# A change to a kernel

A Trainium2 kernel in raw Bass. Each change is traced through the code before it is run; then its result is given, and at the end why.

## The inputs

From the reference program:

~~~python
D_MODEL = 1024
BATCH = 1
SEQ = 256
DEPTH = 4
N_MIXERS = 3
Q_BLOCK = 128
RMS_EPS = 1e-6
SB_HEADS = 16
SB_HEAD_DIM = D_MODEL // SB_HEADS
S5_GROUP = 16
S5_GROUPS = D_MODEL // S5_GROUP
S5_STATE = 64
S5_DT_MIN = 1e-3
S5_DT_MAX = 1e-1
MLA_HEADS = 16
MLA_NOPE = 64
MLA_ROPE = 32
MLA_V = 64
MLA_Q_RANK = 384
MLA_KV_RANK = 256
ROPE_THETA = 10000.0
D_FF = 2816
N_EXPERTS = 8
TOP_K = 2
D_FF_EXPERT = 1408
N_SB = (DEPTH + 2) // 3
N_S5 = (DEPTH + 1) // 3
N_MLA = DEPTH // 3
N_DENSE = (DEPTH + 1) // 2
N_MOE = DEPTH // 2
kernel_name = 'hybrid_stickbreak_s5_mla_moe_trunk'
~~~

The reference program's inputs, by name, type and shape:

~~~text
x: float32 [1, 256, 1024]
norm_mix: float32 [4, 1024]
norm_ffn: float32 [4, 1024]
final_norm: float32 [1024]
sb_w_qkv: float32 [2, 1024, 3072]
sb_w_o: float32 [2, 1024, 1024]
s5_lambda_re: float32 [1, 64, 64]
s5_lambda_im: float32 [1, 64, 64]
s5_log_dt: float32 [1, 64]
s5_b_re: float32 [1, 64, 64, 16]
s5_b_im: float32 [1, 64, 64, 16]
s5_c_re: float32 [1, 64, 16, 64]
s5_c_im: float32 [1, 64, 16, 64]
s5_d: float32 [1, 1024]
s5_w_glu: float32 [1, 1024, 2048]
mla_w_in: float32 [1, 1024, 672]
mla_q_norm: float32 [1, 384]
mla_w_q_b: float32 [1, 384, 1536]
mla_kv_norm: float32 [1, 256]
mla_w_kv_b: float32 [1, 256, 2048]
mla_w_o: float32 [1, 1024, 1024]
ffn_w_gate_up: float32 [2, 1024, 5632]
ffn_w_down: float32 [2, 2816, 1024]
moe_w_router: float32 [2, 1024, 8]
moe_b_router: float32 [2, 8]
moe_w_gate_up: float32 [2, 8, 1024, 2816]
moe_w_down: float32 [2, 8, 1408, 1024]
~~~

## The kernel

This version passes the check below. Parts that the changes do not touch are left out, as marked.

~~~python
from contextlib import ExitStack
import numpy as np
import concourse.bass as bass
from concourse import mybir
F32 = mybir.dt.float32
F32R = mybir.dt.float32r
U32 = mybir.dt.uint32
I32 = mybir.dt.int32
ALU = mybir.AluOpType
ACT = mybir.ActivationFunctionType
AX = mybir.AxisListType
P = 128
# ... lines 13 to 15 left out
KC = D // P
# ... lines 17 to 31 left out
C_ID, C_POW, C_TRI, C_ONE, C_CAUSAL, C_IOTA, C_LOWER, C_ONES, C_COS, C_SIN, C_SEL = (
# ... lines 33 to 139 left out
    for p0, (name, ix, r0, nr, c0, nc_) in enumerate(pieces):
# ... lines 141 to 143 left out
def hybrid_trunk(nc, consts, gain_cols, w_all, x_in, norm_mix, norm_ffn, final_norm, lam_re_in, lam_im_in,
# ... lines 145 to 148 left out
    GU_D, GU_E = widths(FF), widths(FE)
# ... lines 150 to 152 left out
    with ExitStack() as ctx:
# ... lines 154 to 156 left out
        def sem(name):
            sems[name] = ctx.enter_context(nc.semaphore(name))
            return sems[name]
        PS = ctx.enter_context(nc.psum_tensor("PS", [P, 8, 512], F32))
# ... lines 161 to 177 left out
        ident = cst[:, C_ID:C_ID + P]
# ... lines 179 to 206 left out
        s5m = stage(("hTf", [P, KC, L], F32), ("mm", [P, 2, 2, L], F32), ("vv_", [P, 2, L], F32), ("zz", [P, 2, L], F32),
                    ("pp", [P, 2, 2, L], F32), ("y1", [P, 2, 512], F32), ("dd", [P, 2, P], F32), ("yt", [P, 2, L], F32),
                    ("sgl", [P, TT, W], F32), ("prod", [P, TT, W], F32),
                    ("pad_s5", [P, 3 * KB], F32),
                    ("decay", [P, 2, 4, L // 4], F32), ("kb", [P, 2, 4, P], F32), ("xx", [P, 2, 2, 4, L // 4], F32))
        s5g = s5m
# ... lines 213 to 259 left out
        def split3(pe, o, st, mv, start, stop):
            (sh, sl), (mh, mlw) = st, mv
            pe.matmul(o, sh, mlw, start=start, stop=False, skip_group_check=True)
            pe.matmul(o, sl, mh, start=False, stop=False, skip_group_check=True)
            return pe.matmul(o, sh, mh, start=False, stop=stop, skip_group_check=True)
# ... lines 265 to 277 left out
        def load_piece(sp, p0, de=0):
            if TAB0 <= p0 < base["moe0"]:
                sp.wait_ge(s5_o, p0 + 1 - TAB0 + KC - RAW)
# ... lines 281 to 283 left out
            src = w_all[p0] if type(de) is int else \
                w_all[bass.ds(p0 + MOE_PIECES * de, 1)].rearrange("a p n -> (a p) n")
            sp.dma_start(raw[p0 % RAW][:, 0:n], src[:, 0:n]).then_inc(raw_in[p0 % RAW], 16)
        def split_hi(act, p0, de=0):
# ... lines 288 to 294 left out
            act.activation(whi[p0 % SPL][:, 0:n], raw[p0 % RAW][:, 0:n], ACT.Copy).then_inc(hi_done, 1)
        def split_lo(dve, p0, de=0):
            if p0 >= NP:
                return
            n = psize(p0)
            dve.wait_ge(hi_done, p0 + 1 + MOE_PIECES * de)
            dve.tensor_tensor(wlo[p0 % SPL][:, 0:n], raw[p0 % RAW][:, 0:n],
                              whi[p0 % SPL][:, 0:n].bitcast(F32), ALU.subtract).then_inc(lo_done, 1)
        FIRST = psize(0) // 2
        def split_first_hi(act):
            act.wait_ge(raw_in[0], 16)
            act.activation(whi[0][:, 0:FIRST], raw[0][:, 0:FIRST], ACT.Copy).then_inc(first_hi, 1)
            act.activation(whi[0][:, FIRST:2 * FIRST], raw[0][:, FIRST:2 * FIRST], ACT.Copy).then_inc(hi_done, 1)
# ... lines 308 to 314 left out
        def piece_ready(pe, p0, de=0):
# ... lines 316 to 322 left out
        def sp_program(sp):
# ... lines 324 to 351 left out
            sp.wait_ge(s5_o, KC)
# ... lines 353 to 371 left out
        def held_back(n, count):
            return range(base[STAGES[n]] + SPL - count, base[STAGES[n]] + SPL) if 1 <= n < 8 else ()
# ... lines 374 to 391 left out
        def turn_x(pe, n, ks):
            for k in ks:
# ... lines 394 to 402 left out
                for t in range(TT):
                    i = pe.transpose(PS[:, bank, half * L + t * P:half * L + (t + 1) * P],
                                     x[:, t, k * P:(k + 1) * P], ident)
# ... lines 406 to 416 left out
        def xT_act(act, n, ks):
            for k in ks:
                act.wait_ge(nrm_tp, TP0[n] + k + 1)
                act.activation(xT[:, k, :], chunk(n, k), ACT.Copy).then_inc(nrm_hi, 1)
# ... lines 421 to 424 left out
        def rows_hi(act, n, t):
            act.wait_ge(nrm_rs, TT * n + t + 1)
            act.activation(mo["hh"][:, t, :], x[:, t, :], ACT.Copy, scale=stat[:, 2, t:t + 1]).then_inc(m_hi, 1)
# ... lines 428 to 431 left out
        def norm_act(act, n):
            if n in ROUTED:
# ... lines 434 to 441 left out
                for p0 in held_back(n, 1 if n == 3 else 2):
                    split_hi(act, p0)
                return
            if n not in WHOLE:
                if n == 0:
                    act.wait_ge(cols_in, 16)
                for k in range(KC):
                    act.wait_ge(nrm_tp, TP0[n] + k + 1)
                    act.activation(hT_hi[:, k, :], chunk(n, k), ACT.Copy, scale=gain_of(n, k)).then_inc(nrm_hi, 1)
# ... lines 451 to 455 left out
                for p0 in held_back(n, 1):
# ... lines 457 to 459 left out
            for p0 in held_back(n, 2):
# ... lines 461 to 463 left out
            for j in range(4):
                act.wait_ge(nrm_tp, TP0[n] + j + 1)
                act.activation(s5m["hTf"][:, 2 * j:2 * j + 2, :].rearrange("p k l -> p (k l)"), PS[:, j, :],
                               ACT.Copy).then_inc(nrm_hi, 1)
# ... lines 468 to 479 left out
        def norm_dve(dve, n):
# ... lines 481 to 485 left out
            if n not in WHOLE:
# ... lines 487 to 494 left out
                if n in (0, 6):
                    for t in range(TT):
                        dve.wait_ge(nrm_rs, TT * n + t + 1)
                        dve.tensor_scalar(RS_DIAG[:, t, :], ident, stat[:, 2, t:t + 1], None, ALU.mult)\
                            .then_inc(rs_diag, 1)
                for p0 in held_back(n, 2):
                    split_lo(dve, p0)
# ... lines 502 to 509 left out
            for p0 in held_back(n, 2):
                split_lo(dve, p0)
# ... lines 512 to 520 left out
            pool.wait_ge(at_k, PAIRS * (a + 1))
            pool.dma_start(gain[:], gain_src(n)).then_inc(gain_in, 16)
        def keep_warm(pe, bank, count):
            for _ in range(count):
                pe.matmul(PS[:, bank, :], ident, cst[:, C_IOTA:C_IOTA + 512], start=True, stop=True,
                          skip_group_check=True)
        WARM_BANK = (None, 7, 0, 4, 0, 7, 0, 7, None)
        def norm_pe(pe, n):
            if n == 0:
                pe.wait_ge(cst_in, 16)
                for t in range(TT):
                    pe.wait_ge(x_in_s[t], 16)
                    for k in range(KC):
                        bank = CHUNK_AT[0][k][0]
                        i = pe.transpose(PS[:, bank, t * P:(t + 1) * P], x[:, t, k * P:(k + 1) * P], ident)
                        if t == TT - 1:
# ... lines 537 to 543 stand in the diff
                return
            keep_warm(pe, WARM_BANK[n], 4)
            for t in range(TT):
                pe.wait_ge(nrm_h, TT * WHOLE[n] + t + 1)
                for k in range(KC):
                    o = (k % 2) * L + t * P
                    i = pe.transpose(PS[:, k // 2, o:o + P], h[:, t, k * P:(k + 1) * P], ident)
                    if t == TT - 1 and k % 2:
                        i.then_inc(nrm_tp, 1)
            keep_warm(pe, 7, 2)
        def hT_ready(pe, n, k=KC - 1):
            pe.wait_ge(nrm_lo, LO0[n] + k + 1)
        def late_turns(pe, n):
            for t in range(TT):
                x_ready(pe, n, t)
            turn_x(pe, n, range(KC))
# ... lines 560 to 571 left out
        def proj_dve(dve, b0, between=None):
            for i, (c0, w) in enumerate(DCOLS):
# ... lines 574 to 578 left out
                if i < len(DCOLS) - 2:
                    split_lo(dve, b0 + i + SPL)
# ... lines 581 to 642 left out
        def first_columns(pe, p, norm):
# ... lines 644 to 669 left out
            for t in range(TT):
                pe.wait_ge(rs_diag, 2 * (norm // 6) + t + 1)
                last = pe.matmul(PS[:, 0, t * P:(t + 1) * P], ones, RS_DIAG[:, t, :], start=(t == 0), stop=(t == TT - 1),
                                 skip_group_check=True)
            last.then_inc(rs_bc, 1)
        def sb_pe(pe, a, n):
# ... lines 676 to 710 left out
            def scores(i):
# ... lines 712 to 718 left out
                for j in range(2):
                    r = slice(j * HD, (j + 1) * HD)
                    z = PS[:, 2 * (i % 3) + j, :]
                    pe.matmul(z[:, 0:L], KT[r, i, 0:P], QT[r, i, 0:L], start=True, stop=False,
                              skip_group_check=True)
                    last = pe.matmul(z[:, L:L + P], KT[r, i, P:L], QT[r, i, P:L], start=False, stop=False,
                                     skip_group_check=True)
                last.then_inc(at_z, 1)
            def tails(i):
                pe.wait_ge(at_m, PAIRS * a + i + 1)
                sp = SP_[i % 2]
                for j in range(2):
                    z = PS[:, 2 * (i % 3) + j, :]
                    pe.matmul(z[:, 0:L], negtri, sp[:, j, 0:L], start=False, stop=False, skip_group_check=True)
                    pe.matmul(z[:, P:L], negone, sp[:, j, L:L + P], start=False, stop=False, skip_group_check=True)
                    last = pe.matmul(z[:, L:L + P], negtri, sp[:, j, L:L + P], start=False, stop=True,
                                     skip_group_check=True)
                last.then_inc(at_c, 1)
            def values(i):
# ... lines 738 to 743 left out
                for j in range(2):
# ... lines 745 to 747 left out
                    pe.matmul(o, VV[:, 0, c], w[:, j, 0:L], start=True, stop=False, skip_group_check=True)
                    last = pe.matmul(o[:, P:L], VV[:, 1, c], w[:, j, L:L + P], start=False, stop=True,
                                     skip_group_check=True)
# ... lines 751 to 753 left out
            for i in range(PAIRS + 2):
                if i < PAIRS:
                    scores(i)
                if i == 1:
                    keep_warm(pe, 7, 2)
# ... lines 759 to 767 left out
        def sb_act(act, a, n):
# ... lines 769 to 774 left out
            for i, (c0, w) in enumerate(DCOLS):
                act.wait_ge(w_used, b0 + 6 + i + 1)
                split_hi(act, b0 + 6 + i + SPL)
                act.activation(VV[:, 0, c0:c0 + w], PS[:, (2 * i) % 4, 0:w], ACT.Copy, scale=stat[:, 2, 0:1])\
# ... lines 779 to 782 left out
            for i in range(PAIRS + 2):
# ... lines 784 to 800 left out
                if i >= 2:
                    k = i - 2
                    act.wait_ge(at_pv, PAIRS * a + k + 1)
                    act.activation(hT_hi[:, k, :], PS[:, 6 + k % 2, 0:L], ACT.Copy).then_inc(at_oh, 1)
# ... lines 805 to 808 left out
        def sb_dve(dve, a, n):
# ... lines 810 to 816 left out
            for i, (c0, w) in enumerate(DCOLS):
# ... lines 818 to 822 left out
                split_lo(dve, b0 + i + SPL)
            for i, (c0, w) in enumerate(DCOLS):
# ... lines 825 to 828 left out
                split_lo(dve, b0 + 3 + i + SPL)
            for i, (c0, w) in enumerate(DCOLS):
# ... lines 831 to 833 left out
                split_lo(dve, b0 + 6 + i + SPL)
# ... lines 835 to 879 left out
        def dense_pe(pe, f, n):
# ... lines 881 to 913 left out
            for j in range(JD + 2):
# ... lines 915 to 920 left out
                if 1 <= j <= JD:
                    pe.wait_ge(f_mul, JD * f + j)
                    for c in range(GU_D[j - 1][1] // P):
                        for t in range(TT):
                            o = turn_at(j) + c * L + t * P
                            last = pe.transpose(psf[:, o:o + P], ff["act"][:, t, c * P:(c + 1) * P], ident)
# ... lines 927 to 950 left out
        def dense_act(act, f, n):
            b0 = base[f"dense{f}"]
            for j in range(JD + 2):
# ... lines 954 to 964 left out
                if 1 <= j <= JD:
                    m = GU_D[j - 1][1] // P * L
                    act.wait_ge(f_tp, JD * f + j)
                    act.activation(AHI[(j - 1) % 2][:, 0:m], psf[:, turn_at(j):turn_at(j) + m], ACT.Copy)\
# ... lines 969 to 975 left out
        def dense_dve(dve, f, n):
# ... lines 977 to 982 left out
            for j in range(JD):
# ... lines 984 to 987 left out
                split_lo(dve, b0 + ND["g", j] + SPL)
                if f == 0 and j >= 1:
                    s5_powers_dve(dve, j)
                if j >= 2:
                    split_lo(dve, b0 + ND["d", j - 2] + SPL)
# ... lines 993 to 1000 left out
                if j < JD - 1:
                    split_lo(dve, p + SPL)
            low_part(JD - 1)
            split_lo(dve, b0 + ND["u", JD - 1] + SPL)
            if f == 0:
                s5_taps_dve(dve, JD - 1)
            for half in range(2):
                c = slice(half * 512, half * 512 + 512)
                for t in range(TT):
                    if (half, t) == (1, TT - 1):
                        dve.wait_ge(w_used, b0 + 3 * JD)
                    else:
                        dve.wait_ge(f_down, 3 * f + 2 * half + t + 1)
                    i = dve.tensor_tensor(x[:, t, c], x[:, t, c], PS[:, 4 + 2 * t + half, :], ALU.add)
                    if half == 1:
                        i.then_inc(x_up, 1)
        s5_ld, s5_a, s5_g, s5_rows, s5_parT, s5_parE = (sem("s5_ld"), sem("s5_a"), sem("s5_g"), sem("s5_rows"),
                                                        sem("s5_parT"), sem("s5_parE"))
        s5_rd, s5_af, s5_bs = sem("s5_rd"), sem("s5_af"), [sem("s5_bs0"), sem("s5_bs1")]
# ... lines 1020 to 1029 stand in the diff
        def tab_b(c):
            return table(c)[:, T_B].rearrange("p (r q o) -> p r q o", r=4, q=2)
        def tab_w(c):
            return table(c)[:, T_W].rearrange("p (n q s) -> p n q s", n=4, q=2)
        def tab_r(c):
            return table(c)[:, T_R].rearrange("p (a l) -> p a l", a=2)
        R = setup["r_w"]
        r_dtb = setup["r_dt"][:].rearrange("t (g a) -> t g a", a=1).to_broadcast([ST, 2, SS])
        def row(i):
            return R[:, i, :]
        def row2(i):
            return R[:, i, :].rearrange("t (g p) -> t g p", g=2)
        LRDT, ANG, KK, RED, TMP, ABS, A_RE, A_IM, DEN, MAG, CO, SI, F_RE, F_IM = range(14)
        RG = [0]
        def glink(pool, ins):
            RG[0] += 1
# ... lines 1046 to 1109 left out
        def s5_par_pe(pe):
            pe.wait_ge(s5_rows, 1)
            for q, src in enumerate((MAG, CO, SI, F_RE, F_IM)):
                last = pe.transpose(PS[:, 6, q * ST:(q + 1) * ST], row(src), ident[0:ST, 0:ST])
            last.then_inc(s5_parT, 1)
        def s5_par_act(act):
            act.wait_ge(s5_parT, 1)
            act.activation(s5_par[:].rearrange("p a t -> p (a t)"), PS[:, 6, 0:5 * ST], ACT.Copy)\
# ... lines 1118 to 1175 left out
        def s5_tables_pool(pool):
# ... lines 1177 to 1219 left out
            pool.memset(s5m["decay"][:, :, :, 0:1], 0.0)
            pool.memset(s5m["kb"][:], 0.0)
            glink(pool, pool.memset(s5m["xx"][:], 0.0))
            for c in range(2):
                s5_decay_pool(pool, c).then_inc(s5_dec, 1)
        def s5_decay_pool(pool, c):
            m = s5_par[:, 0, 4 * c:4 * c + 4].rearrange("p (t a) -> p t a", a=1).to_broadcast([P, 4, L // 4 - 1])
            return pool.tensor_copy(s5m["decay"][:, c % 2, :, 1:], m)
        def s5_pool(pool):
            for c in range(2, KC):
                pool.wait_ge(s5_x, c - 1)
# ... lines 1231 to 1258 left out
        def s5_taps_dve(dve, c):
            k = [CHAIN_V[0]]
            def link(ins):
                k[0] += 1
                ins.then_inc(chain_v, 1)
                dve.wait_ge(chain_v, k[0])
            o = ff["g_out"][:, T_W].rearrange("p (n q s) -> p n q s", n=4, q=2)
            tmp, af = ff["g_tmp"][:].rearrange("p (n s) -> p n s", n=4), ff["t_af"]
            bt = ff["t_bt"][:, 0:256].rearrange("p (q a s) -> p q a s", q=2, a=1)
            dve.wait_ge(s5_af, 80 * (c + 1))
            if c >= 1:
                dve.wait_ge(s5_ww, 16 * c)
                dve.wait_ge(s5_gp, c + 1)
            b0, b1 = (bt[:, q].to_broadcast([P, 4, P]) for q in range(2))
            dve.tensor_tensor(o[:, :, 0], af[:, :, 0], b0, ALU.mult)
            link(dve.tensor_tensor(tmp, af[:, :, 1], b1, ALU.mult))
            dve.tensor_tensor(o[:, :, 1], af[:, :, 1], b0, ALU.mult)
            link(dve.tensor_tensor(o[:, :, 0], o[:, :, 0], tmp, ALU.add))
            link(dve.tensor_tensor(tmp, af[:, :, 0], b1, ALU.mult))
# ... lines 1278 to 1284 stand in the diff
                if c == 0:
                    pe.wait_ge(nrm_hi, HI0[2] + 4)
                else:
                    pe.wait_ge(s5_m, c)
                w, u = tab_w(c), by4(hTf[:, c, :])
                for q in range(2):
                    for j in range(4):
                        for r in range(4):
                            v = slice(32 * r, 32 * r + 32)
                            last = pe.matmul(PS[:, r, 64 * q:64 * q + 64], w[v, 3 - j, q, :], u[v, :, j],
                                             start=(j == 0), stop=(j == 3), skip_group_check=True)
                last.then_inc(s5_in, 1)
            def kernels(c):
                if c >= 1:
                    pe.wait_ge(s5_ke, c)
                g, b = tab_g(c), tab_b(c)
                for q in range(2):
                    for r in range(4):
                        last = pe.matmul(PS[32 * r:32 * r + 32, 6, 0:P], b[:, r, q, :],
                                         g[:, r, q, 0:4, :].rearrange("p i o -> p (i o)"), start=(q == 0), stop=(q == 1),
                                         skip_group_check=True)
                last.then_inc(s5_k, 1)
            def within(c):
                pe.wait_ge(s5_ke, c + 1)
                pe.wait_ge(s5_dd, c + 1)
                if c >= 2:
                    pe.wait_ge(s5_ge, c - 1)
                o, u = PS[:, 5 + 2 * (c % 2), 0:L], hTf[:, c, :]
                pe.matmul(o, s5m["dd"][:, c % 2, :], u, start=True, stop=False, skip_group_check=True)
                for d in range(4):
                    last = pe.matmul(by4(o)[:, :, d:4], kb[:, c % 2, d, :], by4(u)[:, :, 0:4 - d], start=False,
                                     stop=False, skip_group_check=True)
# ... lines 1317 to 1343 stand in the diff
                    within(i - 1)
                    outputs(i - 1)
            b0 = base["s5"]
            for i, (c0, w) in enumerate(DCOLS):
                for q in range(2):
                    p = b0 + 2 * i + q
                    piece_ready(pe, p)
                    if i == 2 and q == 0:
                        pe.wait_ge(s5_pr, 1)
                    wp = wpiece(p, KC, w)
                    for t in range(TT):
                        if i == 2 and q == 1 and t == 1:
                            pe.wait_ge(x_most, 1)
                            turn_x(pe, 3, range(4))
                        for k in range(KC):
                            if i == 0 and q == 0 and t == 0:
                                pe.wait_ge(s5_yl, k + 1)
                            last = split3(pe, PS[:, 4 * (i % 2) + 2 * q + t, 0:w],
                                          at((hT_hi, hT_lo), slice(None), k, slice(t * P, (t + 1) * P)),
                                          at(wp, slice(None), k, slice(None)), k == 0, k == KC - 1)
                        if i == 2 and q == 1 and t == 0:
                            last.then_inc(p_half, 1)
                    last.then_inc(w_used, 1)
        def s5_act(act):
            act.wait_ge(s5_rd, 32)
            act.wait_ge(s5_dec, 2)
            act.wait_ge(s5_gw, 16 * KC)
            act.wait_ge(s5_ww, 16 * KC)
# ... lines 1372 to 1378 stand in the diff
                        .then_inc(s5_ge, 1)
                    act.wait_ge(s5_ge, k + 1)
                    act.activation(hT_hi[:, k, :], s5m["yt"][:, k % 2, :], ACT.Copy).then_inc(s5_yh, 1)
                if i < KC:
                    if i >= 2:
                        act.wait_ge(s5_cv, i - 1)
                    act.activation(s5m["dd"][:, i % 2, :], ident, ACT.Copy, scale=dT[:, i:i + 1]).then_inc(s5_dd, 1)
                    act.wait_ge(s5_k, i + 1)
                    for r in range(4):
                        v = slice(32 * r, 32 * r + 32)
# ... lines 1389 to 1400 stand in the diff
                    act.wait_ge(x_most, 1)
                    for t in range(TT):
                        sq_most(act, 3, t)
                split_hi(act, b0 + 2 * i + SPL)
                if i >= 1:
                    act.wait_ge(s5_pr, i)
                if i == 2:
                    act.wait_ge(p_half, 1)
                    act.activation(s5g["sgl"][:, 0, 0:w], PS[:, 2, 0:w], ACT.Sigmoid).then_inc(s5_sg, 1)
                    xT_act(act, 3, (0, 2))
                    sq_last(act, 3, 0)
                    act.wait_ge(w_used, b0 + 6)
                    act.activation(s5g["sgl"][:, 1, 0:w], PS[:, 3, 0:w], ACT.Sigmoid).then_inc(s5_sg, 1)
                    break
                act.wait_ge(w_used, b0 + 2 * i + 2)
                g = 4 * (i % 2) + 2
                act.activation(s5g["sgl"][:, :, 0:w], PS[:, g:g + 2, 0:w], ACT.Sigmoid).then_inc(s5_sg, 1)
                split_hi(act, b0 + 2 * i + 1 + SPL)
        def s5_dve(dve):
# ... lines 1420 to 1424 left out
            def low(k):
                dve.wait_ge(s5_yh, k + 1)
                dve.tensor_tensor(hT_lo[:, k, :], s5m["yt"][:, k % 2, :], hT_hi[:, k, :].bitcast(F32), ALU.subtract)\
                    .then_inc(s5_yl, 1)
            mm, vv, zz, pp, xx, decay = (s5m[k] for k in ("mm", "vv_", "zz", "pp", "xx", "decay"))
# ... lines 1430 to 1432 left out
            for c in range(KC):
                rot = tab_r(c).rearrange("p a (r k) -> p a r k", r=4)
                dve.wait_ge(s5_in, c + 1)
# ... lines 1436 to 1438 left out
                last.then_inc(s5_m, 1)
                dve.wait_ge(s5_m, c + 1)
# ... lines 1441 to 1451 left out
                if c >= 2:
                    dve.wait_ge(s5_o, c - 1)
                dve.wait_ge(chain_v, n)
                now, then = slice(1, 64), slice(0, 63)
                dve.tensor_tensor(xx[:, c % 2, 0, :, now], k3(pp[:, 0, 0, :])[:, :, then], k3(pp[:, 1, 1, :])[:, :, then], ALU.add)
                dve.tensor_tensor(xx[:, c % 2, 1, :, now], k3(pp[:, 1, 0, :])[:, :, then], k3(pp[:, 0, 1, :])[:, :, then],
                                  ALU.subtract).then_inc(s5_x, 1)
# ... lines 1459 to 1465 left out
            for i, (c0, w) in enumerate(DCOLS):
                if i == 2:
                    break
                split_lo(dve, b0 + 2 * i + SPL)
                dve.wait_ge(s5_sg, i + 1)
                v = 4 * (i % 2)
                dve.tensor_tensor(s5g["prod"][:, :, 0:w], PS[:, v:v + 2, 0:w], s5g["sgl"][:, :, 0:w], ALU.mult)\
                    .then_inc(s5_pr, 1)
                dve.wait_ge(s5_pr, i + 1)
# ... lines 1475 to 1481 left out
                split_lo(dve, b0 + 2 * i + 1 + SPL)
# ... lines 1483 to 1485 left out
            for t in range(TT):
                dve.wait_ge(s5_sg, t + 3)
                dve.tensor_tensor(s5g["prod"][:, t, 0:w], PS[:, t, 0:w], s5g["sgl"][:, t, 0:w], ALU.mult).then_inc(s5_pr, 1)
                dve.wait_ge(s5_pr, t + 3)
# ... lines 1490 to 1517 left out
        def s5_loads(sp):
            for c in range(KC):
# ... lines 1520 to 1524 left out
                else:
                    sp.wait_ge(s5_o, c - RAW + 1)
# ... lines 1527 to 1529 left out
        class ExpertSems:
            def __init__(self):
                self.silu = sem("x_silu")
                self.mul = sem("x_mul")
# ... lines 1534 to 1551 left out
        ex = ExpertSems()
        JE = len(GU_E)
# ... lines 1554 to 1556 left out
        FIRST_BANKS, NEXT_BANKS = (6, 7, 4, 5), (6, 7, 1, 2)
        def moe_split(m, e, s):
            b = base[f"moe{m}"]
            return (b + MOE_PIECES * e + s, 0) if type(e) is int else (b + s, e)
        def moe_pe(pe, m, n):
# ... lines 1562 to 1567 left out
            for k in range(KC):
# ... lines 1569 to 1572 left out
                r = slice(32 * (k % 4), 32 * (k % 4) + 32)
                last = pe.matmul(PS[r, 1, 0:L], wr[:, k, :], xT[:, k, :], start=(k < 4), stop=(k >= 4),
                                 skip_group_check=True)
            last.then_inc(m_pe, 1)
            pe.wait_ge(m_dve, 3 * m + 1)
            for t in range(TT):
                last = pe.matmul(PS[:, 2, t * NE:(t + 1) * NE], mo["lgt"][:, t * P:(t + 1) * P], cst[:, C_SEL:C_SEL + NE],
                                 start=True, stop=True, skip_group_check=True)
            last.then_inc(m_pe, 1)
            keep_warm(pe, 0, 2)
            pe.wait_ge(m_dve, 3 * m + 3)
            sel = mo["sel"]
            pe.matmul(PS[:, 2, 0:2 * NE], lower, sel[:].rearrange("p t e -> p (t e)"), start=True, stop=False,
                      skip_group_check=True)
            pe.matmul(PS[:, 2, NE:2 * NE], ones, sel[:, 0, :], start=False, stop=True, skip_group_check=True)\
                .then_inc(m_pe, 1)
# ... lines 1589 to 1600 stand in the diff
                        pe.matmul(o, mo["hh"][:, t, k * P:(k + 1) * P], mv, start=(t == 0), stop=False, skip_group_check=True)
                        last = pe.matmul(o, mo["hl"][:, t, k * P:(k + 1) * P], mv, start=False, stop=(t == TT - 1),
                                         skip_group_check=True)
                    if k % 2:
                        last.then_inc(ex.gr, 1)
            def scatter():
                for q, bank in enumerate((1, 6, 7, 4)):
                    t, half = q % 2, q // 2
                    pe.wait_ge(ex.ylo, 2 * m + half + 1)
                    c = slice(half * 512, half * 512 + 512)
                    pe.matmul(PS[:, bank, :], mo["put"][:, t, :], mo["ylo"][:, c], start=True, stop=False,
                              skip_group_check=True)
                    pe.matmul(PS[:, bank, :], mo["put"][:, t, :], mo["yhi"][:, c], start=False, stop=True,
                              skip_group_check=True).then_inc(ex.sc, 1)
            def expert(e, first, last_e, par):
# ... lines 1616 to 1628 left out
                def turn(j):
                    pe.wait_ge(ex.mul, JE * g + j + 1)
                    if j >= 1:
                        pe.wait_ge(ex.alo, JE * g + j)
                    for c in range(GU_E[j][1] // P):
                        last = pe.transpose(PS[:, 3, c * P:(c + 1) * P], mo["mact"][:, c * P:(c + 1) * P], ident)
                    last.then_inc(ex.tp, 1)
                def down(j, between=None):
# ... lines 1637 to 1639 left out
                    pe.wait_ge(ex.alo, JE * g + j + 1)
                    if j == 0:
                        if last_e:
# ... lines 1643 to 1646 left out
                    for half in range(2):
                        if half == 1 and between is not None:
                            turn(between)
                        for c in range(kc):
                            s = slice(c * P, (c + 1) * P)
                            last = split3(pe, PS[:, 4 + half, :], (MHI[j % 2][:, s], MLO[j % 2][:, s]),
                                          at(wp, slice(None), c, slice(half * 512, half * 512 + 512)),
                                          j == 0 and c == 0, j == JE - 1 and c == kc - 1)
                        if last_e and j == JE - 1 and half == 0:
                            last.then_inc(ex.pt, 1)
                    last.then_inc(w_used, 1)
                gate_or_up("g", 0)
                gate_or_up("u", 0)
                if last_e:
                    pe.wait_ge(ex.yhi, g)
                    for t in range(TT):
                        last = pe.transpose(PS[:, 5, t * P:(t + 1) * P], mo["pick"][:, t, 1, :].bitcast(F32), ident)
                    last.then_inc(ex.pt, 1)
                for j in range(1, JE):
                    pe.wait_ge(ex.silu, JE * g + j)
                    gate_or_up("g", j)
                    turn(j - 1)
                    if j >= 2:
# ... lines 1670 to 1677 stand in the diff
            expert(0, True, False, 0)
            expert(1, False, False, 1)
            with pe.Fori(1, NE // 2 - 1) as pair:
                expert(2 * pair, False, False, 0)
                expert(2 * pair + 1, False, False, 1)
            expert(NE - 2, False, False, 0)
            expert(NE - 1, False, True, 1)
            scatter()
            rest_pe(pe, m)
        def moe_act(act, m, n):
            act.wait_ge(m_dve, 3 * m + 2)
            act.activation(mo["gw"][:, :, 1:2], mo["gw"][:, :, 0:1], ACT.Exp).then_inc(m_ge, 1)
            def pair_hi(e, banks):
                for q, bank in enumerate(banks):
                    act.wait_ge(ex.gr, 2 * (NE * m + e) + q + 1)
                    for i in range(2):
                        act.activation(hT_hi[:, 2 * q + i, :], PS[:, bank, i * L:(i + 1) * L], ACT.Copy,
                                       scale=gain_of(n, 2 * q + i)).then_inc(ex.ghi, 1)
            def expert(e, first, last_e, par):
# ... lines 1697 to 1703 left out
                for j in range(JE + 1):
                    if j < JE:
                        w = GU_E[j][1]
                        used("g", j)
                        if j >= 1:
                            act.wait_ge(ex.mul, JE * g + j)
                        act.activation(mo["msg"][:, 0:w], PS[:, 0, 0:w], ACT.Silu).then_inc(ex.silu, 1)
                        sp_("g", j)
                    if j == 0:
                        sp_("u", 0)
                        if last_e:
                            act.wait_ge(ex.pt, 2 * m + 1)
                            act.activation(mo["put"][:].rearrange("p t s -> p (t s)"), PS[:, 5, 0:L], ACT.Copy)\
# ... lines 1717 to 1719 left out
                    act.wait_ge(ex.tp, JE * g + j)
                    act.activation(MHI[(j - 1) % 2][:, 0:wm], PS[:, 3, 0:wm], ACT.Copy).then_inc(ex.ahi, 1)
                    if j < JE:
# ... lines 1723 to 1725 left out
                        if j == JE - 1 and par == 1 and not last_e:
                            pair_hi(e + 1, NEXT_BANKS)
                    else:
                        sp_("d", JE - 2)
                if last_e:
                    act.wait_ge(ex.pt, 2 * m + 2)
                    act.activation(mo["yhi"][:, 0:512], PS[:, 4, :], ACT.Copy).then_inc(ex.put, 1)
                used("d", JE - 1)
                if last_e:
                    act.activation(mo["yhi"][:, 512:1024], PS[:, 5, :], ACT.Copy).then_inc(ex.yhi, 1)
                else:
                    if not first:
                        act.wait_ge(ex.stored, 16 * ((NE - 1) * m + e))
                    act.activation(mo["ysb"][:], psf[:, 2048:3072], ACT.Copy).then_inc(ex.yhi, 1)
                    sp_("d", JE - 1)
            pair_hi(0, FIRST_BANKS)
# ... lines 1742 to 1749 left out
        def moe_dve(dve, m, n):
# ... lines 1751 to 1799 left out
            def pick(e):
                if type(e) is int and e == 0:
                    at_slot = lambda i, a, t: route[:, i, a, t:t + 1]
                else:
                    src = route[:, e:e + 2, 0:2, :] if type(e) is int else route[:, bass.ds(e, 2), 0:2, :]
# ... lines 1805 to 1840 left out
            def add_rows(j):
                dve.wait_ge(ex.rows, 64 * m + 32 * (j + 1))
                for t in range(TT):
                    i = dve.scalar_tensor_tensor(out=x[:, t, :], in0=YG[:, t, :], scalar=mo["gy"][:, t, j:j + 1],
                                                 in1=x[:, t, :], op0=ALU.mult, op1=ALU.add)
                i.then_inc(ex.added, 1)
                dve.wait_ge(ex.added, 2 * m + j + 1)
            def pair_lo(e, banks):
                g = NE * m + e
                for q, bank in enumerate(banks):
                    dve.wait_ge(ex.ghi, 4 * g + 2 * q + 2)
                    for k in (2 * q, 2 * q + 1):
                        dve.scalar_tensor_tensor(out=hT_lo[:, k, :], in0=PS[:, bank, (k % 2) * L:(k % 2 + 1) * L],
                                                 scalar=gain_of(n, k), in1=hT_hi[:, k, :].bitcast(F32),
                                                 op0=ALU.mult, op1=ALU.subtract).then_inc(ex.glo, 1)
            def expert(e, first, last_e, par):
                g = NE * m + e
                def sp_(kind, j):
                    p, de = moe_split(m, e, NX[kind, j])
                    split_lo(dve, p + SPL, de)
                def alo(j):
                    w = GU_E[j][1]
                    dve.wait_ge(ex.ahi, JE * g + j + 1)
                    dve.tensor_tensor(MLO[j % 2][:, 0:w], PS[:, 3, 0:w], MHI[j % 2][:, 0:w].bitcast(F32),
                                      ALU.subtract).then_inc(ex.alo, 1)
                for j in range(JE):
# ... lines 1867 to 1872 stand in the diff
                    p, de = moe_split(m, e, NX["u", j])
                    dve.wait_ge(w_used, p + 1 + MOE_PIECES * de)
                    dve.wait_ge(ex.silu, JE * g + j + 1)
                    dve.tensor_tensor(mo["mact"][:, 0:w], PS[:, 2, 0:w], mo["msg"][:, 0:w], ALU.mult)\
                        .then_inc(ex.mul, 1)
                    if j == JE - 1 and par == 1 and not last_e:
                        sp_("u", j)
                        alo(j)
                        pair_lo(e + 1, NEXT_BANKS)
# ... lines 1882 to 1895 stand in the diff
                        if half == 0:
                            dve.wait_ge(ex.put, 2 * m + 2)
                        else:
# ... lines 1899 to 1911 stand in the diff
            expert(0, True, False, 0)
            where()
            expert(1, False, False, 1)
            with dve.Fori(1, NE // 2 - 1) as pair:
                expert(2 * pair, False, False, 0)
                expert(2 * pair + 1, False, False, 1)
            expert(NE - 2, False, False, 0)
            expert(NE - 1, False, True, 1)
            xadd()
            CHAIN_V[0] = mk[0]
            dve.wait_ge(ex.xa, 4 * (m + 1))
            rest_dve(dve, m)
            for t in range(TT):
                dve.sem_inc(x_up, 1)
        def router_load(pool, m):
# ... lines 1927 to 1968 left out
        def rest_pe(pe, m):
            r = rest[m]
            with pe.If(tokens_left(pe, m)):
                pe.wait_ge(ex.xa, 4 * (m + 1))
                with pe.Fori(0, NE) as e:
                    pe.wait_ge(r.turn, 4 * e + 2)
                    for k in range(KC):
                        for t in range(TT):
                            for i, hx in enumerate((mo["hh"], mo["hl"])):
                                pe.matmul(PS[:, 6 + k // 4, (k % 4) * P:(k % 4 + 1) * P],
                                          hx[:, t, k * P:(k + 1) * P].bitcast(F32), ov["opick"][:, t, :],
                                          start=(t == 0 and i == 0), stop=(t == TT - 1 and i == 1),
                                          skip_group_check=True)
                    for t in range(TT):
                        last = pe.transpose(PS[:, 5, t * P:(t + 1) * P], ov["opick"][:, t, :], ident)
                    last.then_inc(r.moved, 1)
                    with pe.Fori(0, HB) as j:
# ... lines 1986 to 1988 left out
                        for bank, w in ((0, ov["owg"]), (2, ov["owu"])):
                            for k in range(KC):
                                last = pe.matmul(PS[:, bank, 0:P], w[:, k, :], ov["oT"][:, k, :], start=(k == 0),
                                                 stop=(k == KC - 1), skip_group_check=True)
                        last.then_inc(r.made, 1)
                        pe.wait_ge(r.act, i + 1)
                        for half in range(2):
                            last = pe.matmul(PS[:, 4 + half, :], ov["oact"][:], ov["owd"][:, half * 512:half * 512 + 512],
                                             start=True, stop=True, skip_group_check=True)
                        last.then_inc(r.made, 1)
                        pe.wait_ge(r.y, i + 2 + e)
                    for q, bank in enumerate(SCB):
                        last = pe.matmul(PS[:, bank, :], ov["oput"][:, q // 2, :], ov["oy"][:, (q % 2) * 512:(q % 2) * 512 + 512],
                                         start=True, stop=True, skip_group_check=True)
# ... lines 2003 to 2081 left out
        def mla_pe(pe):
# ... lines 2083 to 2094 left out
            keep_warm(pe, 6, 4)
            pe.wait_ge(l_cn, 1)
            for t in range(TT):
                for c in range(CN // P):
                    o = 2048 + c * L + t * P
                    pe.transpose(psf[:, o:o + P], cn[:, t, c * P:(c + 1) * P], ident)
                last = pe.transpose(PS[0:QH, 7, t * P:(t + 1) * P], cn[:, t, CN + ROPE - QH:CN + ROPE], ident)
            last.then_inc(l_tp, 1)
            keep_warm(pe, 0, 5)
            pe.wait_ge(l_lo, 1)
            for i in range(2):
# ... lines 2106 to 2146 left out
                for j in range(HG):
                    for t in range(TT):
                        last = pe.transpose(PS[0:QH, 4 + j // 2, (j % 2) * L + t * P:(j % 2) * L + (t + 1) * P],
                                            qt[:, t, j * QH:(j + 1) * QH], ident)
                    if j % 2:
                        last.then_inc(l_qt, 1)
            def scores(i):
                if i == 0:
                    keep_warm(pe, 2, 3)
# ... lines 2156 to 2161 left out
                pe.matmul(s[:, 0:P], qTm[:, i, 0:P], kTm[:, i, 0:P], start=True, stop=False, skip_group_check=True)
                pe.matmul(s[:, P:P + L], qTm[:, i, P:L], kTm[:, i, 0:L], start=False, stop=False,
                          skip_group_check=True)
                pe.matmul(s[:, 0:P], ident, causal, start=False, stop=True, skip_group_check=True)
                pe.matmul(s[:, L:L + P], ident, causal, start=False, stop=True, skip_group_check=True)\
                    .then_inc(l_s, 1)
            def turn(i):
# ... lines 2169 to 2171 left out
                for c in range(3):
                    last = pe.transpose(PS[:, 4 + i % 2, c * P:(c + 1) * P], ml[f"pb{i % 4}"][:, c * P:(c + 1) * P], ident)
                last.then_inc(l_t, 1)
            def values(i):
# ... lines 2176 to 2180 left out
                pe.matmul(PS[:, 6, o], w[:, 0:P], vm[:, 0, c], start=True, stop=True, skip_group_check=True)
                pe.matmul(PS[:, 7, o], w[:, P:2 * P], vm[:, 0, c], start=True, stop=False, skip_group_check=True)
                pe.matmul(PS[:, 7, o], w[:, 2 * P:3 * P], vm[:, 1, c], start=False, stop=True,
                          skip_group_check=True).then_inc(l_v, 1)
            def turn_out(g):
# ... lines 2186 to 2188 left out
                for c in range(2):
                    for t in range(TT):
                        last = pe.transpose(PS[:, 3, c * L + t * P:c * L + (t + 1) * P],
                                            ml["ot"][:, g % 2, t, c * P:(c + 1) * P], ident)
# ... lines 2193 to 2204 left out
        def mla_act(act):
# ... lines 2206 to 2214 left out
            for k0, k1 in ((0, 2), (2, 4), (4, 5)):
                act.activation(hT_hi[:, k0:k1, :].rearrange("p k l -> p (k l)"), psf[:, 2048 + k0 * L:2048 + k1 * L], ACT.Copy)\
                    .then_inc(l_hi, 1)
            kr = PS[NOPE:QH, 7, 0:L].rearrange("p (a l) -> p a l", a=1).to_broadcast([ROPE, HG, L])
            act.activation(kTm[NOPE:QH, 0:HG, :], kr, ACT.Copy).then_inc(l_kr, 1)
            for i in range(2):
# ... lines 2221 to 2223 left out
                act.activation(qt[:, 0, :].rearrange("p (a n) -> p a n", a=2), PS[:, 0:2, 0:384], ACT.Copy)\
# ... lines 2225 to 2227 left out
                for j in range(0, 4, 2):
                    act.activation(kTm[0:NOPE, HG * i + 2 * j:HG * i + 2 * j + 2, :],
                                   PS[0:NOPE, 4 + j, :].rearrange("p (a l) -> p a l", a=2), ACT.Copy).then_inc(l_ke, 1)
                act.wait_ge(w_used, b0 + 4 + 2 * i)
                act.activation(vm[:, 0, 512 * i:512 * i + 512], PS[:, 0, :], ACT.Copy).then_inc(l_va, 1)
                split_hi(act, b0 + 3 + 2 * i + SPL)
                for j in range(0, 4, 2):
                    act.wait_ge(l_qt, 4 * i + j + 1)
                    act.activation(qTm[:, HG * i + 2 * j:HG * i + 2 * j + 2, :],
                                   PS[0:QH, 4 + j, :].rearrange("p (a l) -> p a l", a=2), ACT.Copy).then_inc(l_qe, 1)
# ... lines 2238 to 2251 left out
        def out_hi(act, g):
            act.wait_ge(l_ot, g + 1)
            act.activation(hT_hi[:, 2 * g:2 * g + 2, :].rearrange("p k l -> p (k l)"), PS[:, 3, :], ACT.Copy)\
                .then_inc(l_oh, 1)
        def mla_dve(dve):
# ... lines 2257 to 2289 left out
            split_lo(dve, b0 + SPL)
            split_lo(dve, b0 + 1 + SPL)
# ... lines 2292 to 2304 left out
            for i in range(2):
# ... lines 2306 to 2316 left out
                split_lo(dve, b0 + 2 + 2 * i + SPL)
# ... lines 2318 to 2323 left out
                split_lo(dve, b0 + 3 + 2 * i + SPL)
# ... lines 2325 to 2394 left out
        def _(dve):
            norm_dve(dve, 0)
            for p0 in range(1, SPL):
                split_lo(dve, p0)
# ... lines 2399 to 2476 left out
~~~

## The check

Each version is built for the chip and then run in the instruction-level simulator with its race detector on. The run must end, and the outputs must be finite and agree with the reference within bounds. A version can fail by a data race, a semaphore race, a deadlock, NaN or inf, wrong values, a read of memory that it has not written, or a refusal by the build. The simulator fills memory that was never written with NaN and refuses most reads of bytes that still belong to an earlier tile.

## Change 1, to the kernel above

~~~diff
--- before.py
+++ after.py
@@ -537,7 +537,7 @@
                             i.then_inc(nrm_tp, 1)
                 return
             if n == 4:
-                keep_warm(pe, WARM_BANK[n], 4)
+                keep_warm(pe, WARM_BANK[n], 1)
                 for t in range(TT):
                     x_ready(pe, n, t)
                 turn_x(pe, n, range(KC))
@@ -1020,10 +1020,10 @@
         s5_pa, s5_gp, s5_gd, s5_dec = sem("s5_pa"), sem("s5_gp"), sem("s5_gd"), sem("s5_dec")
         s5_gw, s5_ww, s5_cn = sem("s5_gw"), sem("s5_ww"), sem("s5_cn")
         s5_tw = [sem("s5_tw0"), sem("s5_tw1")]
-        s5_in, s5_m, s5_x, s5_o, s5_y1, s5_k, s5_ke, s5_dd = (
-            sem("s5_in"), sem("s5_m"), sem("s5_x"), sem("s5_o"), sem("s5_y1"), sem("s5_k"), sem("s5_ke"), sem("s5_dd"))
-        s5_cv, s5_ac, s5_ge, s5_yh, s5_yl, s5_sg, s5_pr = (
-            sem("s5_cv"), sem("s5_ac"), sem("s5_ge"), sem("s5_yh"), sem("s5_yl"), sem("s5_sg"), sem("s5_pr"))
+        s5_in, s5_m, s5_x, s5_o, s5_k, s5_ke, s5_dd = (
+            sem("s5_in"), sem("s5_m"), sem("s5_x"), sem("s5_o"), sem("s5_k"), sem("s5_ke"), sem("s5_dd"))
+        s5_cv, s5_ge, s5_yh, s5_yl, s5_sg, s5_pr = (
+            sem("s5_cv"), sem("s5_ge"), sem("s5_yh"), sem("s5_yl"), sem("s5_sg"), sem("s5_pr"))
         T_G, T_W, T_B, T_R = slice(0, 1280), slice(1280, 2304), slice(2304, 2560), slice(2560, 3072)
         def tab_g(c):
             return table(c)[:, T_G].rearrange("p (r q i o) -> p r q i o", r=4, q=2, i=5)
@@ -1278,7 +1278,7 @@
             CHAIN_V[0] = k[0]
             dve.tensor_tensor(o[:, :, 1], o[:, :, 1], tmp, ALU.subtract).then_inc(s5_gd, 1)
         def s5_pe(pe):
-            hTf, xx, kb, y1 = s5m["hTf"], s5m["xx"], s5m["kb"], s5m["y1"]
+            hTf, xx, kb = s5m["hTf"], s5m["xx"], s5m["kb"]
             by4 = lambda a: a.rearrange("p (k i) -> p k i", i=4)
             def inputs(c):
                 table_in(pe, c)
@@ -1317,27 +1317,17 @@
                 last.then_inc(s5_cv, 1)
             def outputs(c):
                 pe.wait_ge(s5_x, c + 1)
-                if c >= 1:
-                    pe.wait_ge(s5_y1, c)
                 g = tab_g(c)
-                o = PS[0:64, 4, :].rearrange("p (i o) -> p i o", i=4)
-                for r in range(4):
-                    for q in range(2):
-                        last = pe.matmul(o[:, :, 32 * r:32 * r + 32], xx[:, c % 2, q, r, :], g[:, r, q, 1:5, :],
-                                         start=(q == 0), stop=(q == 1), skip_group_check=True)
-                last.then_inc(s5_o, 1)
-            def joined(c):
-                pe.wait_ge(s5_y1, c + 1)
                 o = by4(PS[:, 5 + 2 * (c % 2), 0:L])
                 for i in range(4):
-                    last = pe.matmul(o[:, :, i], y1[0:64, c % 2, i * P:(i + 1) * P], ident[0:64, 0:64], start=False,
-                                     stop=(i == 3), skip_group_check=True)
-                last.then_inc(s5_ac, 1)
-            for i in range(KC + 2):
+                    for q in range(2):
+                        for r in range(4):
+                            last = pe.matmul(o[32 * r:32 * r + 32, :, i], g[:, r, q, 1 + i, :], xx[:, c % 2, q, r, :],
+                                             start=False, stop=(q == 1), skip_group_check=True)
+                last.then_inc(s5_o, 1)
+            for i in range(KC + 1):
                 if i < KC:
                     inputs(i)
-                if i >= 2:
-                    joined(i - 2)
                 if i < KC:
                     kernels(i)
                 if 1 <= i <= KC:
@@ -1372,7 +1362,7 @@
             for i in range(KC + 2):
                 if i >= 2:
                     k = i - 2
-                    act.wait_ge(s5_ac, k + 1)
+                    act.wait_ge(s5_o, k + 1)
                     if k >= 2:
                         act.wait_ge(s5_yl, k - 1)
                     act.activation(s5m["yt"][:, k % 2, :], PS[:, 5 + 2 * (k % 2), 0:L], ACT.Gelu_apprx_tanh)\
@@ -1389,12 +1379,6 @@
                         last = act.activation(s5m["kb"][v, i % 2, :, v], PS[v, 6, 0:P].rearrange("p (d o) -> p d o", d=4),
                                               ACT.Copy)
                     last.then_inc(s5_ke, 1)
-                if 1 <= i <= KC:
-                    k = i - 1
-                    act.wait_ge(s5_o, k + 1)
-                    if k >= 2:
-                        act.wait_ge(s5_ac, k - 1)
-                    act.activation(s5m["y1"][0:64, k % 2, :], PS[0:64, 4, :], ACT.Copy).then_inc(s5_y1, 1)
             b0 = base["s5"]
             for i, (c0, w) in enumerate(DCOLS):
                 if i == 2:
@@ -1589,12 +1573,14 @@
             pe.matmul(PS[:, 3, 0:NE], ones, sel[:, 0, :], start=True, stop=False, skip_group_check=True)
             pe.matmul(PS[:, 3, 0:NE], ones, sel[:, 1, :], start=False, stop=True, skip_group_check=True)
             keep_warm(pe, 0, 1)
-            def gather(e, banks):
+            def gather(e, banks, up_read=0):
                 g = NE * m + e
                 pe.wait_ge(ex.pick, g + 2)
                 if type(e) is int and e == 0:
                     pe.wait_ge(m_lo, TT * (m + 1))
                 for k in range(KC):
+                    if k == KC - 2 and up_read:
+                        pe.wait_ge(ex.mul, up_read)
                     o = PS[:, banks[k // 2], (k % 2) * L:(k % 2 + 1) * L]
                     for t in range(TT):
                         mv = mo["pick"][:, t].rearrange("p i s -> p (i s)")
@@ -1670,8 +1656,7 @@
                         down(j - 2)
                     gate_or_up("u", j)
                 if par == 1 and not last_e:
-                    pe.wait_ge(ex.mul, JE * g + JE)
-                    gather(e + 1, NEXT_BANKS)
+                    gather(e + 1, NEXT_BANKS, JE * g + JE)
                 down(JE - 2, JE - 1)
                 down(JE - 1)
             gather(0, FIRST_BANKS)
@@ -1867,6 +1852,8 @@
                     sp_("g", j)
                     if j >= 1:
                         alo(j - 1)
+                    if j == 2 and last_e:
+                        add_rows(0)
                     if j >= 2:
                         sp_("d", j - 2)
                     w = GU_E[j][1]
@@ -1882,14 +1869,10 @@
                         continue
                     if j == JE - 1:
                         alo(j)
-                        if last_e:
-                            add_rows(1)
                     sp_("u", j)
                     if j == 1 and par == 1 and not last_e:
                         dve.wait_ge(ex.gr, 2 * g + 2)
                         pick(e + 1)
-                    if j == JE - 2 and last_e:
-                        add_rows(0)
                 if last_e:
                     for half in range(2):
                         c = slice(half * 512, half * 512 + 512)
@@ -1899,13 +1882,16 @@
                             dve.wait_ge(ex.yhi, g + 1)
                         dve.tensor_tensor(mo["ylo"][:, c], PS[:, 4 + half, :], mo["yhi"][:, c].bitcast(F32), ALU.subtract)\
                             .then_inc(ex.ylo, 1)
+                    add_rows(1)
                 else:
                     sp_("d", JE - 2)
                     sp_("d", JE - 1)
             pick(0)
-            for p0 in held_back(n, 2 if n == 3 else 3):
+            held = list(held_back(n, 2 if n == 3 else 3))
+            split_lo(dve, held[0])
+            pair_lo(0, FIRST_BANKS)
+            for p0 in held[1:]:
                 split_lo(dve, p0)
-            pair_lo(0, FIRST_BANKS)
             weights()
             link(dve.tensor_reduce(mo["cmx"][:], PS[:, 3, 0:NE], AX.X, ALU.max))
             dve.tensor_copy(most[:, m:m + 1], mo["cmx"][:]).then_inc(m_ovf, 1)
~~~

### Trace

1. The hunks in order.
 - norm_pe, n == 4: `keep_warm` count 4 → 1, bank 0.
 - Semaphores: `s5_y1` and `s5_ac` are dropped.
 - s5_pe: `y1` is unbound. `outputs` writes banks 5/7 directly in place of bank 4, `joined` goes, and the loop is KC+1 trips.
 - s5_act: the gelu waits on `s5_o` in place of `s5_ac`, and the y1 copy goes.
 - moe_pe: `gather` gets `up_read`, and the `ex.mul` wait moves to before k = 6 (bank 2).
 - moe_dve: `add_rows(0)` moves to j == 2, `add_rows(1)` to after `ylo`, and `pair_lo(0)` to after the first held `split_lo`.

2. Warm count. `WARM_BANK[4]` is 0. The matmuls carry no increment and their result is overwritten, so three fewer change no counter. The printed waits do not count them.

3. Does the new `outputs` compute the same thing?
 - Old: o[k, i, 32r+o] = Σp xx[p,k]·g[p,1+i,o], then `joined` used lhsT = y1 against the identity, giving bank[m, 4k+i] += y1[k, i·128+m].
 - New: lhsT = `g[:, r, q, 1 + i, :]` is [128,32] and rhs = `xx[:, c % 2, q, r, :]` is [128,64], so out[32r+o, 4k+i] = Σp g·xx.
 - The output `o[32*r:32*r+32, :, i]` is [32,64] with step 4. These are the same sums, with q adding both halves. Index 1+i reaches 4 of 5 (T_G is 1280 = 4·2·5·32). The values agree.

4. Is the operand form legal? K is 128, M is 32, and the output starts at partitions 0, 32, 64, 96. `kernels` already writes `PS[32 * r:32 * r + 32, 6, 0:P]` that way. The stepped output was used by `joined`. The operands are the old pair with roles swapped, so no new dtype appears.

5. Do the written-bits let it accumulate? `within(c)` opens with start=True on `PS[:, 5 + 2 * (c % 2), 0:L]`, 128 partitions by 256 columns, so the Trainium skill's PSUM page has the bits cleared over that bank's four quadrants and set on all 256 columns. `within`'s remaining matmuls and all of `outputs` use start=False, so they add. `within(i - 1)` and `outputs(i - 1)` are adjacent on the PE, and no other start=True hits banks 5 or 7 in between. All K = 128 products use the full row height, so there are no differing row tiles in one bank among them. This holds.

6. Waits removed with the y1 path.
 - `outputs` waited `s5_y1 >= c`, protecting bank 4 from overwrite before ACT read it. Bank 4 is no longer written in this loop.
 - ACT waited `s5_ac >= k - 1` for its y1 slot, which is no longer written.
 - Reuse of banks 5/7: `within(c)` waits `s5_ge >= c - 1` for c ≥ 2, which is the gelu of c−2 on the same bank. For c = 2 that is 1, meaning gelu 0 is done; for c = 7 it is 6, meaning gelu 5 is done, bank 7. Closed by that wait.

7. Does ACT read a complete bank? `act.wait_ge(s5_o, k + 1)`, and `s5_o` rises on the last matmul of outputs(k). The tensor engine page states matmuls complete in program order, so `within(k)` and all 32 products have landed. At k = 7 the value is 8, reached in PE trip 8 of 9. ACT trip 9 is the last.

8. Other users of `s5_o`. DVE waits `s5_o >= c - 1` before overwriting xx[c%2]: outputs(c−2) is the last reader and its last matmul signals. SP's waits protect tables. outputs(c) itself waited `s5_x >= c + 1`, so DVE is past the rotation reads of table c that feed that xx. The increment point is still after the last table read on the PE.

9. Could PE and ACT now block each other?
 - PE trip 0: inputs(0), kernels(0). ACT trip 0: dd, `s5_k >= 1`, ke.
 - PE trip 1: kernels(1) waits ke 1, within(0) needs ke 1 and dd 1, outputs(0) gives `s5_o` = 1. ACT trip 1 takes k 2.
 - ACT trip 2: `s5_o >= 1` is met, gelu 0, then `s5_cv >= 1` is met.
 - PE trip 3: within(2) waits `s5_ge >= 1`, given in ACT trip 2 before anything that needs PE trip 3.
 - Middle, ACT trip 5: `s5_o >= 4` comes from PE trip 4, whose within(3) needs `s5_ge >= 2`, ACT trip 3. No cycle.
 - Last: PE trip 8 needs ge 6 (ACT trip 7). The gelu's `s5_yl >= k - 1` is unchanged and its source now runs no later. Where DVE calls `low` is left out.

10. The projection after the loop. Bank 0 is written at `s5_yl >= 1`. DVE's reads of banks 0–3 for c = 7 precede `s5_x` = 8, which outputs(7) waited for. Banks 5/7 are written at i = 1, after `s5_yl` 8, so all gelus are done. Nothing of bank 4 is outstanding.

11. The gather wait. NEXT_BANKS = (6, 7, 1, 2): k = 0..5 fill 6, 7, 1 and k = 6, 7 fill bank 2. DVE's `mact` reads bank 2 and increments `ex.mul`. KC − 2 = 6, so the wait stands just before bank 2's first write. Are 6, 7, 1 free without it?
 - Their last readers are the previous `pair_hi`/`pair_lo` and, for bank 1, the router read.
 - `ex.pick >= g + 2` still heads gather. `pick(e + 1)` is at DVE trip j == 1 of this expert, later in DVE order than those reads, and pair_lo had itself waited for `ex.ghi`.
 - ACT reads banks 6, 7, 1 next only after `ex.gr`. hT_hi is overwritten after `ex.gr` too, which follows the gate and up matmuls in PE order.

12. Truth test `k == KC - 2 and up_read`. For e = 1 it is a positive integer. Inside Fori it is a register expression, and an ordinary object is true, which emits the wait. The expression class is not printed and the pages do not say, so this is a residual risk, not a fault shown.

13. Cycle check: ACT's `pair_hi` waits `ex.gr`, PE waits `ex.mul`, and DVE issues that multiply before `alo(j)` and `pair_lo`. The multiply needs only `ex.silu` and `w_used`, both earlier. No loop.

14. add_rows. `add_rows(0)` waits `ex.rows >= 64 m + 32`. `add_rows(1)` waits +64, which comes after `ex.added` rises. The order 0 then 1 is kept. `add_rows(1)` now follows the two `ylo` subtractions and precedes `xadd()`, so the x chain stays DVE-ordered through `dve.wait_ge(ex.added, 2 * m + j + 1)`. `scatter` needs only `ylo`, so delaying the second add cannot starve it. JE's value and the pool code that fills YG are left out. JE must exceed 2 for the j == 2 call, and FE = 1408 over at most 512 columns gives at least 3.

15. Held splits. `held` has 2 entries at n = 3 and 3 at n = 7, so `held[0]` exists. Piece order is kept, so `lo_done` counts the same. `pair_lo(0)` waits `ex.ghi`, from `pair_hi(0)` after gather(0), which needs `pick(0)` and `m_lo`, not weight pieces. hT_lo's old PE readers precede gather(0) on the PE, so the shorter prefix of splits loses no order. `weights()` still runs after `pair_lo`, as before.

16. Weighing. No fault appears in the printed lines. The riskiest new access is ACT's gelu read of banks 5/7 now fed directly by `outputs`; it is closed by `act.wait_ge(s5_o, k + 1)` one way and `s5_ge` in `within` the other. The left-out YG code and the truth test keep some doubt. The forecast is that it will pass.

Verdict before the run: it passes the check (chance of passing: 86 in 100).

### Result

The version was refused by the build.

~~~text
ValueError: Cannot take boolean of RuntimeValue at compile time! Try & or | instead
  line 2436, in _: moe_pe(pe, 0, 3)
  line 1667, in moe_pe: expert(2 * pair + 1, False, False, 1)
  line 1659, in expert: gather(e + 1, NEXT_BANKS, JE * g + JE)
  line 1582, in gather: if k == KC - 2 and up_read:
~~~

## Trying a fix

Step 12 named this risk: at `k == KC - 2`, `and up_read` asks for the boolean of `JE * g + JE`, a RuntimeValue when `expert(2 * pair + 1, False, False, 1)` runs inside `Fori`. The repair has to decide whether a wait exists without testing that value, so the default becomes None and the test an identity.

~~~diff
--- before.py
+++ after.py
@@ -1574,5 +1574,5 @@
             pe.matmul(PS[:, 3, 0:NE], ones, sel[:, 1, :], start=False, stop=True, skip_group_check=True)
             keep_warm(pe, 0, 1)
-            def gather(e, banks, up_read=0):
+            def gather(e, banks, up_read=None):
                 g = NE * m + e
                 pe.wait_ge(ex.pick, g + 2)
@@ -1580,5 +1580,5 @@
                     pe.wait_ge(m_lo, TT * (m + 1))
                 for k in range(KC):
-                    if k == KC - 2 and up_read:
+                    if k == KC - 2 and up_read is not None:
                         pe.wait_ge(ex.mul, up_read)
                     o = PS[:, banks[k // 2], (k % 2) * L:(k % 2 + 1) * L]
~~~

`up_read is not None` is an ordinary Python bool for an integer and for a RuntimeValue, and `gather(0, FIRST_BANKS)` still emits no wait. The wait on `ex.mul` takes the same expression as before the change, only before k = 6. The build had stopped early, so a second fault may be hidden: the direct `outputs` into banks 5 and 7, the moved `add_rows`, or the earlier `pair_lo(0, FIRST_BANKS)`. Traced orders support a pass. Chance of passing: 82 in 100.

The patched version passed the check.

The run confirms that the identity test builds and that the version passes the check; the patched version was not run on a chip. The patch cures the fault and gives up nothing of the change: the wait on `ex.mul` stays just before k = 6, and `gather(0, FIRST_BANKS)` still has none. The other hunks passed together with it, and none was tested alone.

## Why change 1 failed

The deciding rule is in the message itself: a value that depends on a loop register has no truth while the program is built. KC is 8, so for k = 0 to 5 the left side of the test is false and `up_read` is never looked at; its truth is taken first at k = 6. The call from `expert(1, False, False, 1)` passes a plain integer, so it builds.

Before the change, `pe.wait_ge(ex.mul, JE * g + JE)` handed the same expression straight to the wait, under `if par == 1 and not last_e:`, which tests only Python values.

On a chip. The build refuses this version, so no program exists and nothing reaches a chip.

The trace in hindsight. Step 12 went wrong. It found the exact place, "Inside Fori it is a register expression", then assumed that "an ordinary object is true, which emits the wait", and left it as "a residual risk, not a fault shown". Nothing supported that default.

The printed code pointed the other way. The same `gather` guards its other test with `type(e) is int and e == 0`, `load_piece` and `pick` branch on `type(...) is int`, and `rest_pe` tests the tokens with `pe.If(...)`. `gather` and `pick` ask the type before they compare `e`, `load_piece` chooses by type how to index `w_all`, and `pe.If` leaves its test to the running program; the new line did none of these.

Step 16 then called the gelu read of PSUM the riskiest access and left the truth test as some doubt, though the build meets that test before anything is simulated. The trace named no second fault, and the patched version, which keeps the s5 hunks, passed the check.

To carry over. When a change makes an argument optional and tests it with plain truth, list every caller and check whether one, such as a call inside `Fori`, passes a register expression; test for absence with `is not None` there.
